# A change to a kernel

A Trainium2 kernel in Tile for eight cores. Each change is traced through the code before it is run; then its result is given, and at the end why.

## The inputs

From the reference program:

~~~python
D_MODEL = 1024
BATCH = 1
SEQ = 256
DEPTH = 2
GRID_W = 64
HEAD_DIM = 64
BRANCH_WIDTH = 512
N_BRANCHES = 4
FOURIER_GROUPS = 8
FOURIER_GROUP_DIM = BRANCH_WIDTH // FOURIER_GROUPS
GQA_Q_HEADS = 8
GQA_KV_HEADS = 2
MLSTM_HEADS = 4
MLSTM_HEAD_DIM = BRANCH_WIDTH // MLSTM_HEADS
MLSTM_CHUNK = 128
DIFF_HEADS = 4
DIFF_QK_DIM = 64
DIFF_V_DIM = 2 * DIFF_QK_DIM
REL_BUCKETS = 32
REL_MAX_DIST = 128
Q_BLOCK = 128
D_FF = 2816
CONV_W = 3
ROPE_BASE = 10000.0
EPS = 1e-6
A_W = BRANCH_WIDTH
B_Q_W = GQA_Q_HEADS * HEAD_DIM
B_KV_W = GQA_KV_HEADS * HEAD_DIM
C_W = BRANCH_WIDTH
C_GATE_W = 4 * MLSTM_HEADS
D_QK_W = DIFF_HEADS * 2 * DIFF_QK_DIM
D_V_W = DIFF_HEADS * DIFF_V_DIM
GATE_W = N_BRANCHES * D_MODEL
SPLIT_WIDTHS = (A_W, B_Q_W, B_KV_W, B_KV_W, C_W, C_W, C_W, C_W, C_GATE_W, D_QK_W, D_QK_W, D_V_W, GATE_W)
IN_WIDTH = A_W + B_Q_W + 2 * B_KV_W + 4 * C_W + C_GATE_W + 2 * D_QK_W + D_V_W + GATE_W
kernel_name = 'hybrid_fourier_gqa_mlstm_diffattn_encoder'
def setup_float32(seed: int = 0) -> dict:
    key = jax.random.key(0)
    ks = jax.random.split(key, 17)
    nrm = lambda k, shape: jax.random.normal(k, shape, F32)
    gate_base = jnp.array([0.0, 3.0, 0.0, 3.0], F32)[None, :, None]
    return {
        'x': nrm(ks[0], (BATCH, SEQ, D_MODEL)),
        'norm_mix_g': 1.0 + 0.02 * nrm(ks[1], (DEPTH, D_MODEL)),
        'w_in': nrm(ks[2], (DEPTH, D_MODEL, IN_WIDTH)) * D_MODEL ** -0.5,
        'mlstm_gate_bias': gate_base + 0.1 * nrm(ks[3], (DEPTH, 4, MLSTM_HEADS)),
        'qk_norm_g': 1.0 + 0.02 * nrm(ks[4], (DEPTH, 2, HEAD_DIM)),
        'mlstm_norm_g': 1.0 + 0.02 * nrm(ks[5], (DEPTH, BRANCH_WIDTH)),
        'diff_lambda': 0.1 * nrm(ks[6], (DEPTH, 4, DIFF_QK_DIM)),
        'diff_norm_g': 1.0 + 0.02 * nrm(ks[7], (DEPTH, DIFF_V_DIM)),
        'rel_bias': 0.5 * nrm(ks[8], (REL_BUCKETS, DIFF_HEADS)),
        'w_branch': nrm(ks[9], (DEPTH, N_BRANCHES, BRANCH_WIDTH, D_MODEL)) * BRANCH_WIDTH ** -0.5,
        'w_out': nrm(ks[10], (DEPTH, D_MODEL, D_MODEL)) * D_MODEL ** -0.5,
        'norm_ffn_g': 1.0 + 0.02 * nrm(ks[11], (DEPTH, D_MODEL)),
        'w_up': nrm(ks[12], (DEPTH, D_MODEL, 2 * D_FF)) * D_MODEL ** -0.5,
        'conv_w': nrm(ks[13], (DEPTH, CONV_W, D_FF)) * CONV_W ** -0.5,
        'conv_b': 0.02 * nrm(ks[14], (DEPTH, D_FF)),
        'w_down': nrm(ks[15], (DEPTH, D_FF, D_MODEL)) * D_FF ** -0.5,
        'final_norm_g': 1.0 + 0.02 * nrm(ks[16], (D_MODEL,)),
    }
def setup_float32(seed=0):
    import zlib
    import numpy as np
    out = dict(_drawn_inputs(seed))
    spreads = {}
    factors = {'qk_norm_g': 8.0,
     'mlstm_norm_g': 6.618,
     'diff_norm_g': 4.496,
     'norm_ffn_g': 2.754,
     'conv_b': 3.888,
     'final_norm_g': 2.871}
    for name, (base, spread) in spreads.items():
        noise = np.random.default_rng([zlib.crc32(name.encode()), seed]).standard_normal(out[name].shape)
        drawn = base * np.exp(spread * noise) if base else spread * noise
        out[name] = __import__('jax').numpy.asarray(drawn.astype(out[name].dtype))
    for name, factor in factors.items():
        out[name] = (out[name] * factor).astype(out[name].dtype)
    return out
def setup_inputs():
    return {k: jnp.asarray(v).astype(jnp.bfloat16) for k, v in setup_float32(0).items()}
~~~

## The kernel

This version passes the check below. Parts that the changes do not touch are left out, as marked.

~~~python
import math
import ml_dtypes
import numpy as np
import concourse.bass as bass
from concourse import mybir
BF = mybir.dt.bfloat16
F32 = mybir.dt.float32
HF = mybir.dt.float16
AF = mybir.ActivationFunctionType
ALU = mybir.AluOpType
AX = mybir.AxisListType
# ... lines 12 to 17 stand in the diff
        "w_branch": (None, None, None, eight),
        "w_out": (None, None, eight),
# ... lines 20 to 23 left out
def _rel_bucket(rel):
# ... lines 25 to 29 left out
        / np.float32(math.log(128 / max_exact)) * np.float32(half - max_exact)
    ).astype(np.int32)
# ... lines 32 to 39 stand in the diff
    ang = 2 * np.pi * np.outer(t, t) / 256.0
    cs, sn = np.cos(ang), np.sin(ang)
# ... lines 42 to 66 left out
        for u, (off, sc) in enumerate([(c * 128, 0.125), (c * 128, 0.125), (0, 1.0), (128, 1.0)]):
# ... lines 68 to 73 left out
    return dict(kb=kb.astype(NB16), kh=kh, hot=hot.astype(NB16))
def kernel(tc, ins, outs):
    nc = tc.nc
    V, S, T, P, D = nc.vector, nc.scalar, nc.tensor, nc.gpsimd, nc.sync
    pid = nc.partition_id()
    vpid = V.partition_id()
    tpid = T.partition_id()
    vc = vpid % 2
# ... lines 82 to 88 left out
    with (
# ... lines 90 to 93 left out
        tc.tile_pool(name="dr", bufs=1, space=bass.MemoryType.DRAM) as dp,
# ... lines 95 to 98 left out
    ):
# ... lines 100 to 103 left out
        X = cp.tile([128, 2, 1024], BF, name="X")
# ... lines 105 to 116 left out
        ones = cp.tile([128, 1], BF, name="ones")
# ... lines 118 to 141 left out
        def load(dst, src, depth=None):
            i = D.dma_start(out=dst, in_=src)
            if depth is not None and len(loads) >= depth:
                tc.add_manual_dep(i.ins, loads[-depth].ins.name,
                                  mybir.DependencyInfo(mybir.DependencyClass.Sync, mybir.DependencyReason.DATA), reason="pace")
            loads.append(i)
        W = [dict() for _ in range(2)]
        def wtile(l, name, shape):
            W[l][name] = wp.tile(shape, BF, name="wu" if name == "wu" else f"{name}{l}")
            return W[l][name]
        def load_cols(dst, l, col, n, depth, split):
            win = ins["w_in"][l].rearrange("(k p) n -> p k n", p=128)
            step = 8 // split
            for k in range(0, 8, step):
                load(dst[:, k:k + step], win[:, k:k + step, bass.ds(col, n)] if not isinstance(col, int) else win[:, k:k + step, col:col + n], depth)
        def load_proj(l, depth, split):
            hh = h * 128
# ... lines 159 to 188 stand in the diff
                load(wo[:, k:k + 4], src[:, k:k + 4], depth)
        def load_ffn(l, depth):
            wu = wtile(l, "wu", [128, 8, 704])
            src = ins["w_up"][l].rearrange("(k p) n -> p k n", p=128)
            for s in range(2):
                for k in range(0, 8, 4):
                    load(wu[:, k:k + 4, s * 352:(s + 1) * 352], src[:, k:k + 4, bass.ds(pid * 352 + s * 2816, 352)], depth)
            wd = wtile(l, "wd", [128, 3, 1024])
# ... lines 197 to 203 stand in the diff
        load_proj(1, 4, 2)
        load_mix(1, 4, 2)
        load_ffn(1, 4)
        def rsq(out_, in_, n):
            P.tensor_tensor(out=out_, in0=in_, in1=mh[:, 0:n], op=ALU.pow)
        mxg = cp.tile([128, 16], F32, name="mxg")
# ... lines 210 to 215 stand in the diff
        hog = cp.tile([128, 2], F32, name="hog")
        dgn = cp.tile([128, 2], F32, name="dgn")
        biasF = cp.tile([128, 256], BF, name="biasF")
        dg = [[[cp.tile([128, 128], BF, name=f"dg{l}{t}{i}") for i in range(3)] for t in range(3)] for l in range(2)]
        lam_init = [0.8 - 0.6 * math.exp(-0.3 * l) for l in range(2)]
        def warm(func):
            j = tp.tile([128, 1], F32, name="warm")
            S.activation(out=j[:], in_=dm[:], func=func)
        def exchange(pay, dst):
            with tc.collective(replica_groups=GROUPS, shared_outs=[dst], sems=1) as cc:
                inc = cc.remote_dma_broadcast_einops(dst, pay, remote_sem=cc.sems[0], repeat="R p f -> S p R f")
                cc.wait_inc(cc.sems[0], inc, acquire=[dst])
        def exchange2(pay, dst, ssq, sdst):
            with tc.collective(replica_groups=GROUPS, shared_outs=[dst, sdst], sems=2) as cc:
                inc = cc.remote_dma_broadcast_einops(dst, pay, remote_sem=cc.sems[0], repeat="R p f -> S p R f")
# ... lines 231 to 249 stand in the diff
                V.tensor_reduce(out=ssq[:], in_=sall[:].rearrange("p r j -> p j r"), axis=AX.X, op=ALU.add)
            ms = ap.tile([128, 2], F32, name="ms")
            V.tensor_scalar(out=ms[:], in0=ssq[:], scalar1=1.0 / 1024, scalar2=EPS, op0=ALU.mult, op1=ALU.add)
# ... lines 253 to 269 stand in the diff
            rsq(ro[:], s2[:], 1)
# ... lines 271 to 286 stand in the diff
            u = st["u"]
            for k in range(8):
                T.matmul(ps, wt[:, k, :], u[:, k, bass.ds(tcc * 128, 128)] if q else u[:, k, :], start=(k == 0), stop=(k == 7))
        def toks(ps, wt, j):
            u = st["u"]
            for k in range(8):
                T.matmul(ps, u[:, k, j * 128:(j + 1) * 128] if j < 2 else u[:, k, bass.ds(tcc * 128, 128)], wt[:, k, :], start=(k == 0), stop=(k == 7))
        def pjt():
            return pj.tile([128, 512], F32, name="j")
# ... lines 296 to 322 stand in the diff
            T.matmul(pcu[:, 0, 1:2], TU, sp[:, 0, 1:2], start=False, stop=True)
# ... lines 324 to 445 stand in the diff
            yield
# ... lines 447 to 510 stand in the diff
            yield
# ... lines 512 to 518 stand in the diff
            py = pb.tile([128, 512], F32, name="b")[:, 0:128]
# ... lines 520 to 533 stand in the diff
            yield
# ... lines 535 to 584 stand in the diff
        T.transpose(ppt, prm[:], ident[0:16, 0:16])
        V.tensor_copy(out=mxg[:], in_=ppt)
        u = ap.tile([128, 8, 256], HF, name="um")
        ssq0 = tp.tile([128, 2], F32, name="ssq0")
        V.memset(ssq0[:], 0.0)
        for g in range(4):
            pt = pj.tile([128, 1024], BF, name="j")[:, 0:512].rearrange("p (a b) -> p a b", a=2)
            for k in range(2):
                kk = g * 2 + k
                for j in range(2):
                    T.transpose(pt[:, k, j * 128:(j + 1) * 128], X[:, j, kk * 128:(kk + 1) * 128], ident)
                if g % 2 == 0 or k == 1:
                    V.tensor_scalar(out=u[:, kk], in0=pt[:, k], scalar1=mxg[:, kk:kk + 1], scalar2=None, op0=ALU.mult)
# ... lines 598 to 602 left out
        V.tensor_copy(out=kf[:, 0:128], in_=kb[:, 0:128])
        V.tensor_copy(out=kf[:, 128:384], in_=kb[:, 768:1024])
        V.memset(ONE, 1.0)
        pt = pc.tile([128, 1024], BF, name="c")[:, 0:256]
        for j in range(2):
            T.transpose(pt[:, j * 128:(j + 1) * 128], X[:, j, bass.ds(tpid * 128, 128)], ident)
        xr = ap.tile([128, 256], F32, name="xr0")
        V.tensor_copy(out=xr[:], in_=pt)
        V.tensor_copy(out=gbf[:].unsqueeze(3), in_=gbias[:].rearrange("p l (g h) -> p l g h", h=4)[:, :, :, bass.ds(vh, 1)])
        warm(AF.Softplus)
        def set_rope(l):
            rg = ropeg[l]
            for u0, gi in ((0, 0), (2, 1)):
                V.tensor_tensor(out=rg[:, u0:u0 + 2, 0, :], in0=rope[:, u0:u0 + 2, 0, :],
                                in1=gb[:, l, gi:gi + 1, :].to_broadcast([128, 2, 64]), op=ALU.mult)
                V.tensor_tensor(out=rg[:, u0:u0 + 2, 1, 0:32], in0=rope[:, u0:u0 + 2, 1, 0:32],
                                in1=gb[:, l, gi:gi + 1, 32:64].to_broadcast([128, 2, 32]), op=ALU.mult)
                V.tensor_tensor(out=rg[:, u0:u0 + 2, 1, 32:64], in0=rope[:, u0:u0 + 2, 1, 32:64],
                                in1=gb[:, l, gi:gi + 1, 0:32].to_broadcast([128, 2, 32]), op=ALU.mult)
# ... lines 622 to 627 stand in the diff
            P.dma_start(out=hbd[:], in_=hbs[:])
            P.dma_start(out=biasF[:], in_=bass.AP(tensor=hbd[:].tensor, offset=hbd[bass.ds(h, 1)].offset, ap=[[1, 128], [1, 256]]))
            yield
            set_rope(0)
# ... lines 632 to 648 stand in the diff
            yield
            ppt = pd.tile([128, 1024], BF, name="d")[:, 0:24]
# ... lines 651 to 653 left out
                V.tensor_copy(out=ccv[0:m, i, :], in_=ppt[0:m, i * 8:(i + 1) * 8])
# ... lines 655 to 660 stand in the diff
                for i in range(3):
# ... lines 662 to 665 left out
        def keep_warm(n):
            ps = pd.tile([128, 512], F32, name="d")
# ... lines 668 to 680 stand in the diff
            warm(AF.Gelu_apprx_tanh)
            MG = ap.tile([128, 8, 256], HF, name="MG")
            exchange(st["acc"][:], MG[:])
            keep_warm(6)
# ... lines 685 to 694 stand in the diff
            _, rc2 = rstd_cols(sall)
            keep_warm(6)
            def up(s, i):
                ps = pjt()[:, 0:256]
                for k in range(8):
# ... lines 700 to 709 stand in the diff
                pcv = pc.tile([128, 512], F32, name="c")[:, 0:256]
# ... lines 711 to 713 left out
                S.activation(out=ge[0:m], in_=pcv[0:m], func=AF.Gelu_apprx_tanh, bias=ccv[0:m, i, 6 + l:7 + l])
                gr = tp.tile([128, 256], F32, name=f"gr{i}")
                V.tensor_tensor(out=gr[0:m], in0=ge[0:m], in1=R2[0:m], op=ALU.mult)
                geR.append(gr)
            def hmul(i):
                V.tensor_tensor(out=hT[0:MM[i], i, :], in0=geR[i][0:MM[i]], in1=lin[i][0:MM[i]], op=ALU.mult)
            lin.append(up(1, 0))
# ... lines 721 to 732 left out
            for i in range(3):
                for g in range(4):
# ... lines 735 to 737 left out
                    if i == 2:
                        if g % 2 == 0:
                            S.copy(out=DP[:, g * 2:g * 2 + 2, :], in_=pds[g])
                        else:
                            V.tensor_copy(out=DP[:, g * 2:g * 2 + 2, :], in_=pds[g])
            DR = ap.tile([128, 8, 256], BF, name="DR")
            with tc.collective(replica_groups=GROUPS, shared_outs=[DR[:]], sems=1) as cc:
                (recv,) = cc.sems
                inc = cc.remote_dma_broadcast_einops(DR[:], DP[:], remote_sem=recv, rearrange="R p S f -> S p R f")
                cc.wait_inc(recv, inc, acquire=[DR[:]])
            keep_warm(6)
            if l == 0:
# ... lines 750 to 759 stand in the diff
                for j in range(2):
                    T.matmul(ps[:, j, :], xr2[:, j * 128:(j + 1) * 128], identf, start=True, stop=False)
                    for k in range(8):
                        T.matmul(ps[:, j, :], DR[:, k, j * 128:(j + 1) * 128], ident, start=False, stop=(k == 7))
                xo = tp.tile([128, 2, 128], BF, name="xo")
                V.tensor_tensor(out=xo[:], in0=ps, in1=gfin[:].unsqueeze(1).to_broadcast([128, 2, 128]), op=ALU.mult)
                sp = tp.tile([128, 2], F32, name="spf")
                jk = tp.tile([128, 2, 128], F32, name="jkf")
                for j in range(2):
                    S.activation(out=jk[:, j, :], in_=ps[:, j, :], func=AF.Square, accum_out=sp[:, j:j + 1])
                FX = ap.tile([128, 8, 256], BF, name="FX")
                sallf = ap.tile([128, 8, 2], F32, name="sallF")
                exchange2(xo[:].rearrange("p a b -> p (a b)"), FX[:], sp[:], sallf[:])
                _, rf = rstd_cols(sallf)
# ... lines 774 to 779 left out
~~~

## The check

Each version is built for the chip and then run in the instruction-level simulator with its race detector on. The run must end, and the outputs must be finite and agree with the reference within bounds. A version can fail by a data race, a semaphore race, a deadlock, NaN or inf, wrong values, a read of memory that it has not written, or a refusal by the build. The simulator fills memory that was never written with NaN and refuses most reads of bytes that still belong to an earlier tile. Tile gives a tile its slot at its first write; tiles of one tag take their slots in the order in which the code first writes them, while other ready work may be reordered; a deadlock over slots is found when the kernel is built. The race detector takes semaphore waits and drains, with what follows from them, as order. Queue order serves between TensorE's matmuls and transposes, except in the row-tile case below; on another engine it does not order a compute instruction's write after an earlier compute instruction's read, whatever the distance. It also counts as data races, when nothing orders them, two engines on one PSUM bank and 32-partition quadrant, reads included; two matmuls from different row tiles of one tiling mode into one bank and quadrant; and two Pool instructions in which different Q7 cores both read or both write the same 16 partitions, the cores being counted from each operand's start partition. A wait on an engine's compute instruction covers its earlier compute instructions. Most reads of SBUF or PSUM bytes last written under another tensor's name are refused, padding included.

## Change 1, to the kernel above

~~~diff
--- before.py
+++ after.py
@@ -12,6 +12,7 @@
 GROUPS = [list(range(8))]
 EPS = 1e-6
 NB16 = ml_dtypes.bfloat16
+LOG=[]
 def input_shard_spec():
     eight = ("core_a", "core_b", "hbm")
     return {
@@ -32,8 +33,8 @@
     large = np.minimum(large, half - 1)
     return np.where(rel > 0, half, 0) + np.where(n < max_exact, n, large)
 ORDER = (
-    "r c c c r s c c c s c b b d s c d c d c b b c c d d b a d c b d a b d a b y s s g g g g m m m m",
-    "r c c c r c c c c b b d c d c d c b b c c d d b a d c b d a b d a b y g g g g m m m m",
+    "sssssssssssrrrrqqqqvvvveeccccccccccccccccccccccccccdddddddddddddddddddbbbbbbbbbbbbbbbbbbbbbbbbaaaaaaxggggggggggggymmmmmmmmmmm",
+    "rrrrqqqqvvvveeccccccccccccccccccccccccccdddddddddddddddddddbbbbbbbbbbbbbbbbbbbbbbbbaaaaaaxggggggggggggymmmmmmmmmmm",
 )
 def _tables():
     t = np.arange(256)
@@ -159,30 +160,26 @@
             kv = h // 2 * 64
             wg = wtile(l, "wg16", [128, 8, 16])
             load_cols(wg[:], l, 3328, 16, depth, 1)
-            wC = wtile(l, "wC", [128, 8, 512])
-            wD = wtile(l, "wD", [128, 8, 384])
-            wB = wtile(l, "wB", [128, 8, 256])
-            wA = wtile(l, "wA", [128, 8, 128])
-            def one(w_, i, off):
-                load_cols(w_[:, :, i * 128:(i + 1) * 128], l, hh + off, 128, depth, split)
-            for i, off in enumerate((1792, 1280, 2816)):
-                one(wC, i, off)
-            one(wB, 0, 512)
-            load_cols(wB[:, :, 128:192], l, kv + 1024, 64, depth, 1)
-            load_cols(wB[:, :, 192:256], l, kv + 1152, 64, depth, 1)
-            for i, off in enumerate((3856, 3344)):
-                one(wD, i, off)
-            one(wC, 3, 2304)
-            one(wD, 2, 4368)
-            one(wA, 0, 0)
+            def one(name, off):
+                load_cols(wtile(l, name, [128, 8, 128])[:], l, hh + off, 128, depth, split)
+            one("Ck", 1792)
+            one("Cq", 1280)
+            one("Co", 2816)
+            one("Bq", 512)
+            kvt = wtile(l, "Bkv", [128, 8, 128])
+            load_cols(kvt[:, :, 0:64], l, kv + 1024, 64, depth, 1)
+            load_cols(kvt[:, :, 64:128], l, kv + 1152, 64, depth, 1)
+            one("Dk", 3856)
+            one("Dq", 3344)
+            one("Cv", 2304)
+            one("Dv", 4368)
+            one("A", 0)
         def load_mix(l, depth, split):
-            wg = wtile(l, "wgate", [128, 8, 512])
             for n in GORD:
-                load_cols(wg[:, :, n * 128:(n + 1) * 128], l, pid * 128 + 4880 + n * 1024, 128, depth, split)
-            wb = wtile(l, "wb", [128, 16, 128])
+                load_cols(wtile(l, f"G{n}", [128, 8, 128])[:], l, pid * 128 + 4880 + n * 1024, 128, depth, split)
             src = ins["w_branch"][l].rearrange("n (k p) m -> p (n k) m", p=128)
             for n in GORD:
-                load(wb[:, n * 4:(n + 1) * 4], src[:, n * 4:(n + 1) * 4], depth)
+                load(wtile(l, f"M{n}", [128, 4, 128])[:], src[:, n * 4:(n + 1) * 4], depth)
             wo = wtile(l, "wo", [128, 8, 128])
             src = ins["w_out"][l].rearrange("(k p) m -> p k m", p=128)
             for k in range(0, 8, 4):
@@ -197,7 +194,7 @@
             for i in range(2):
                 load(wd[:, i], ins["w_down"][l, i * 128:(i + 1) * 128], depth)
             load(wd[0:96, 2], ins["w_down"][l, 256:352], depth)
-        GORD = (2, 0, 3, 1)
+        GORD, YORD = (2, 0, 3, 1), (2, 0, 3, 1)
         load_proj(0, None, 1)
         load_mix(0, 4, 2)
         load_ffn(0, 4)
@@ -210,6 +207,7 @@
         prc = cp.tile([128, 20], F32, name="prc")
         ccv = cp.tile([128, 3, 8], F32, name="ccv")
         gown = cp.tile([128, 4], F32, name="gown")
+        ghalf = cp.tile([128, 2], F32, name="ghalf")
         ropeg = [cp.tile([128, 4, 2, 64], F32, name=f"ropeg{l}") for l in range(2)]
         lam = cp.tile([128, 2], F32, name="lam")
         gbf = cp.tile([128, 2, 4], F32, name="gbf")
@@ -231,19 +229,21 @@
                 cc.wait_inc(cc.sems[0], inc, acquire=[dst])
                 inc = cc.remote_dma_broadcast_einops(sdst, ssq, remote_sem=cc.sems[1], repeat="R p f -> S p R f")
                 cc.wait_inc(cc.sems[1], inc, acquire=[sdst])
-        def send_x(xn, g_own, dst, nm):
+        def send_x(ps, c1, g1, base, baseg, dst, xname, nm):
             pay = tp.tile([128, 256], HF, name="pay")
-            V.tensor_scalar(out=pay[:], in0=xn, scalar1=g_own, scalar2=None, op0=ALU.mult)
+            V.scalar_tensor_tensor(out=pay[:], in0=ps, scalar=g1, in1=baseg, op0=ALU.mult, op1=ALU.add)
+            xn = ap.tile([128, 256], F32, name=xname)
+            V.scalar_tensor_tensor(out=xn[:], in0=ps, scalar=c1, in1=base, op0=ALU.mult, op1=ALU.add)
             sq = tp.tile([128, 256], BF, name="sqs")
-            S.activation(out=sq[:], in_=xn, func=AF.Square)
-            ps = pc.tile([128, 512], F32, name="c")[:, 0:2]
-            for j in range(2):
-                T.matmul(ps[:, j:j + 1], sq[:, j * 128:(j + 1) * 128], ones[:, 0:1], start=True, stop=True)
+            S.activation(out=sq[:], in_=xn[:], func=AF.Square)
+            pq = pc.tile([128, 512], F32, name="c")[:, 0:2]
+            for j in range(2):
+                T.matmul(pq[:, j:j + 1], sq[:, j * 128:(j + 1) * 128], ones[:, 0:1], start=True, stop=True)
             sp = tp.tile([128, 2], F32, name="sp")
-            V.tensor_copy(out=sp[:], in_=ps)
+            V.tensor_copy(out=sp[:], in_=pq)
             sall = ap.tile([128, 8, 2], F32, name="sall" + nm)
             exchange2(pay[:], dst[:], sp[:], sall[:])
-            return sall
+            return xn, sall
         def rstd_cols(sall, ssq=None):
             if ssq is None:
                 ssq = tp.tile([128, 2], F32, name="ssq")
@@ -253,17 +253,16 @@
             rc = ap.tile([128, 2], F32, name="rc")
             rsq(rc[:], ms[:], 2)
             return ms, rc
-        def rstd_rows(rc):
+        def rows_mm(rc):
             ps = pc.tile([128, 512], F32, name="c")[:, 0:256]
             for j in range(2):
                 T.matmul(ps[:, j * 128:(j + 1) * 128], rc[:, j:j + 1].to_broadcast([128, 128]), identf, start=True, stop=True)
-            R = ap.tile([128, 256], F32, name="R")
-            S.copy(out=R[:], in_=ps)
-            return R
+            return ps
         def normed(po, ps_of, nm, post):
             junk = tp.tile([128, 128], F32, name=nm + "jk")
             so = tp.tile([128, 1], F32, name=nm + "so")
             S.activation(out=junk[:], in_=po, func=AF.Square, accum_out=so[:])
+            yield
             s2 = tp.tile([128, 1], F32, name=nm + "s2")
             V.tensor_scalar(out=s2[:], in0=so[:], scalar1=1.0 / 128, scalar2=EPS, op0=ALU.mult, op1=ALU.add)
             ro = tp.tile([128, 1], F32, name=nm + "ro")
@@ -271,16 +270,21 @@
             yield
             ob = tp.tile([128, 128], HF, name=nm + "ob")
             S.activation(out=ob[:], in_=po, func=AF.Copy, scale=ro[:])
+            yield
             pt = ps_of()
             T.transpose(pt, ob[:], identh)
+            yield
             post(pt)
-        def softmax_exp(ps, nm):
-            mx = tp.tile([128, 2], F32, name=nm + "mx")
-            pr = tp.tile([128, 2, 256], HF, name=nm + "p")
+            yield
+        def softmax_exp(pss, nm):
+            mx = [tp.tile([128, 1], F32, name=f"{nm}mx{i}") for i in range(2)]
+            pr = [tp.tile([128, 256], HF, name=f"{nm}p{i}") for i in range(2)]
             sm = tp.tile([128, 2], F32, name=nm + "sm")
             for i in range(2):
-                V.tensor_reduce(out=mx[:, i:i + 1], in_=ps[:, i, :], axis=AX.X, op=ALU.max, negate=True)
-                S.activation(out=pr[:, i, :], in_=ps[:, i, :], func=AF.Exp, bias=mx[:, i:i + 1], accum_out=sm[:, i:i + 1])
+                V.tensor_reduce(out=mx[i][:], in_=pss[i], axis=AX.X, op=ALU.max, negate=True)
+                yield
+                S.activation(out=pr[i][:], in_=pss[i], func=AF.Exp, bias=mx[i][:], accum_out=sm[:, i:i + 1])
+                yield
             return pr, sm
         st = {}
         def feat(ps, wt, q):
@@ -296,27 +300,30 @@
         def gen_r(l):
             st["rc_ms"] = rstd_cols(st.get("sall"), st.pop("ssq", None))
             yield
-            st["R"] = rstd_rows(st["rc_ms"][1])
+            ps = rows_mm(st["rc_ms"][1])
+            yield
+            R = ap.tile([128, 256], F32, name="R")
+            S.copy(out=R[:], in_=ps)
+            st["R"] = R
+            yield
+            warm(AF.Exp)
             yield
         def gen_c(l):
-            wC, wg = W[l]["wC"], W[l]["wg16"]
+            w = W[l]
             psg = pc.tile([128, 512], F32, name="c")[:, 0:32].rearrange("p (j g) -> p j g", j=2)
             for j in range(2):
-                toks(psg[:, j, :], wg[:], j)
+                toks(psg[:, j, :], w["wg16"][:], j)
             yield
             ms, rc = st["rc_ms"]
             gs4 = tp.tile([128, 2, 4], F32, name="gs4")
             for j in range(2):
                 V.scalar_tensor_tensor(out=gs4[:, j, :].unsqueeze(2), in0=psg[:, j, :].rearrange("p (g h) -> p g h", h=4)[:, :, bass.ds(vh, 1)],
                                        scalar=rc[:, j:j + 1], in1=gbf[:, l, :].unsqueeze(2), op0=ALU.mult, op1=ALU.add)
+            yield
             gi = gs4[:].rearrange("p j (d t) -> p t d j", t=2)
             sp = tp.tile([128, 2, 2], F32, name="spl")
             S.activation(out=sp[:], in_=gi[:, 1], func=AF.Softplus, scale=-1.0)
             yield
-            psk = pjt()
-            feat(psk[:, 0:256], wC[:, :, 0:128], False)
-            yield
-            warm(AF.Exp)
             pcu = pc.tile([128, 512], F32, name="c")[:, 0:4].rearrange("p (d j) -> p d j", d=2)
             T.matmul(pcu[:, 0, 0:1], TU, sp[:, 0, 0:1], start=True, stop=True)
             T.matmul(pcu[:, 0, 1:2], ONE, sp[:, 0, 0:1], start=True, stop=False)
@@ -324,122 +331,137 @@
             T.matmul(pcu[:, 1, 0:1], TL, sp[:, 1, 0:1], start=True, stop=False)
             T.matmul(pcu[:, 1, 0:1], ONE, sp[:, 1, 1:2], start=False, stop=True)
             T.matmul(pcu[:, 1, 1:2], TL, sp[:, 1, 1:2], start=True, stop=True)
+            yield
             ac = tp.tile([128, 2, 2], F32, name="ac")
             V.tensor_tensor(out=ac[:], in0=gi[:, 0], in1=pcu, op=ALU.add)
             bq = tp.tile([128, 2], F32, name="bq")
             V.tensor_copy(out=bq[:].unsqueeze(2), in_=pcu[:, :, bass.ds(vc, 1)])
             yield
-            psq = pjt()
-            for i in range(2):
-                feat(psq[:, i * 128:(i + 1) * 128], wC[:, :, 128 + i * 128:256 + i * 128], True)
-            yield
-            R = st["R"]
-            KC = tp.tile([128, 256], HF, name="KC")
-            V.scalar_tensor_tensor(out=KC[:], in0=psk[:, 0:256], scalar=128.0 ** -0.5, in1=R[:], op0=ALU.mult, op1=ALU.mult)
-            QO = tp.tile([128, 2, 128], HF, name="QO")
-            V.tensor_tensor(out=QO[:], in0=psq[:, 0:256].rearrange("p (a b) -> p a b", a=2), in1=R[:, bass.ds(vc * 128, 128)].unsqueeze(1).to_broadcast([128, 2, 128]), op=ALU.mult)
-            yield
             psa = pc.tile([128, 512], F32, name="c")[:].rearrange("p (d s) -> p d s", d=2)
             for d in range(2):
                 for j in range(2):
                     T.matmul(psa[:, d, j * 128:(j + 1) * 128], ac[:, d, j:j + 1].to_broadcast([128, 128]), identf, start=True, stop=True)
-            pqk = pc.tile([128, 512], F32, name="c")[:, 0:256]
-            T.matmul(pqk, QO[:, 0, :], KC[:], start=True, stop=True)
+            yield
             am = tp.tile([128, 2, 256], F32, name="am")
             mx_ = tp.tile([128, 2], F32, name="mx_")
             nm = tp.tile([128, 2], F32, name="nm")
-            wgt = tp.tile([128, 2, 256], F32, name="wgt")
             for i in range(2):
                 V.tensor_tensor_reduce(out=am[:, i, :], in0=psa[:, i, :], in1=MASK[:, i, :], scale=1.0, scalar=0.0,
                                        op0=ALU.add, op1=ALU.max, accum_out=mx_[:, i:i + 1])
+            yield
             V.tensor_scalar(out=nm[:], in0=mx_[:], scalar1=-1.0, scalar2=None, op0=ALU.mult)
-            for i in range(2):
-                S.activation(out=wgt[:, i, :], in_=am[:, i, :], func=AF.Exp, bias=nm[:, i:i + 1])
+            yield
+            wgt = [tp.tile([128, 256], F32, name=f"wgt{i}") for i in range(2)]
+            S.activation(out=wgt[0][:], in_=am[:, 0, :], func=AF.Exp, bias=nm[:, 0:1])
+            yield
+            S.activation(out=wgt[1][:], in_=am[:, 1, :], func=AF.Exp, bias=nm[:, 1:2])
+            yield
             fl = tp.tile([128, 2], F32, name="fl")
             V.tensor_tensor(out=fl[:], in0=nm[:], in1=bq[:], op=ALU.add)
+            yield
             fle = tp.tile([128, 2], F32, name="fle")
             S.activation(out=fle[:], in_=fl[:], func=AF.Exp)
             yield
-            psv = pjt()[:, 0:256].rearrange("p (a b) -> p a b", a=2)
-            for j in range(2):
-                toks(psv[:, j, :], wC[:, :, 384:512], j)
-            VC = tp.tile([128, 2, 128], HF, name="VC")
-            for j in range(2):
-                S.activation(out=VC[:, j, :], in_=psv[:, j, :], func=AF.Copy, scale=rc[:, j:j + 1])
-            so_ = tp.tile([128, 128], F32, name="so_")
-            S.activation(out=so_[:], in_=QO[:, 1, :], func=AF.Tanh, scale=0.5)
+            pqk = pc.tile([128, 512], F32, name="c")[:, 0:256]
+            T.matmul(pqk, st["QO"][:, 0, :], st["KC"][:], start=True, stop=True)
             yield
             tf = tp.tile([128, 2, 256], BF, name="tf")
             den = tp.tile([128, 2], F32, name="den")
             for i in range(2):
-                V.tensor_tensor_reduce(out=tf[:, i, :], in0=pqk, in1=wgt[:, i, :], scale=1.0, scalar=0.0,
+                V.tensor_tensor_reduce(out=tf[:, i, :], in0=pqk, in1=wgt[i][:], scale=1.0, scalar=0.0,
                                        op0=ALU.mult, op1=ALU.add, accum_out=den[:, i:i + 1])
+            yield
             dn = tp.tile([128, 2], F32, name="dn")
             V.scalar_tensor_tensor(out=dn[:], in0=den[:], scalar=-1.0, in1=fle[:], op0=ALU.mult, op1=ALU.max)
+            yield
             V.tensor_tensor(out=dn[:], in0=dn[:], in1=den[:], op=ALU.max)
+            yield
             rd = tp.tile([128, 2], F32, name="rd")
             V.reciprocal(out=rd[:], in_=dn[:])
+            yield
             dC = tp.tile([128, 2, 128], BF, name="dC")
             for i in range(2):
                 V.tensor_scalar(out=dC[:, i, :], in0=ident, scalar1=rd[:, i:i + 1], scalar2=None, op0=ALU.mult)
+            yield
+            pw = pc.tile([128, 512], F32, name="c")[:, 0:256]
+            for j in range(2):
+                for i in range(2):
+                    T.matmul(pw[:, j * 128:(j + 1) * 128], tf[:, i, j * 128:(j + 1) * 128], dC[:, i, :], start=(i == 0), stop=(i == 1))
+            yield
+            wT = tp.tile([128, 2, 128], BF, name="cwT")
+            V.tensor_copy(out=wT[:].rearrange("p a b -> p (a b)"), in_=pw)
+            yield
+            po = pc.tile([128, 512], F32, name="c")[:, 0:128]
+            for j in range(2):
+                T.matmul(po, wT[:, j, :], st["VC"][:, j, :], start=(j == 0), stop=(j == 1))
+            yield
+            yield from normed(po, lambda: pc.tile([128, 1024], HF, name="c")[:, 0:128], "c",
+                              lambda pt: V.tensor_tensor(out=st["yo"][2][:], in0=pt, in1=st["OG"][:], op=ALU.mult))
+        def gen_q(l):
+            w = W[l]
+            psk = pjt()
+            feat(psk[:, 0:256], w["Ck"][:], False)
+            yield
+            KC = tp.tile([128, 256], HF, name="KC")
+            V.scalar_tensor_tensor(out=KC[:], in0=psk[:, 0:256], scalar=128.0 ** -0.5, in1=st["R"][:], op0=ALU.mult, op1=ALU.mult)
+            st["KC"] = KC
+            yield
+            psq = pjt()
+            feat(psq[:, 0:128], w["Cq"][:], True)
+            feat(psq[:, 128:256], w["Co"][:], True)
+            yield
+            QO = tp.tile([128, 2, 128], HF, name="QO")
+            V.tensor_tensor(out=QO[:], in0=psq[:, 0:256].rearrange("p (a b) -> p a b", a=2), in1=st["R"][:, bass.ds(vc * 128, 128)].unsqueeze(1).to_broadcast([128, 2, 128]), op=ALU.mult)
+            st["QO"] = QO
+            yield
+        def gen_v(l):
+            w = W[l]
+            psv = pjt()[:, 0:256].rearrange("p (a b) -> p a b", a=2)
+            for j in range(2):
+                toks(psv[:, j, :], w["Cv"][:], j)
+            yield
+            rc = st["rc_ms"][1]
+            VC = tp.tile([128, 2, 128], HF, name="VC")
+            st["VC"] = VC
+            for j in range(2):
+                S.activation(out=VC[:, j, :], in_=psv[:, j, :], func=AF.Copy, scale=rc[:, j:j + 1])
+            yield
+            so_ = tp.tile([128, 128], F32, name="so_")
+            S.activation(out=so_[:], in_=st["QO"][:, 1, :], func=AF.Tanh, scale=0.5)
+            yield
             OG = tp.tile([128, 128], F32, name="OG")
             V.tensor_scalar(out=OG[:], in0=so_[:], scalar1=1.0, scalar2=hog[:, l:l + 1], op0=ALU.add, op1=ALU.mult)
-            yield
-            pw = pc.tile([128, 512], F32, name="c")[:, 0:256]
-            for j in range(2):
-                for i in range(2):
-                    T.matmul(pw[:, j * 128:(j + 1) * 128], tf[:, i, j * 128:(j + 1) * 128], dC[:, i, :], start=(i == 0), stop=(i == 1))
-            wT = tp.tile([128, 2, 128], BF, name="cwT")
-            V.tensor_copy(out=wT[:].rearrange("p a b -> p (a b)"), in_=pw)
-            yield
-            po = pc.tile([128, 512], F32, name="c")[:, 0:128]
-            for j in range(2):
-                T.matmul(po, wT[:, j, :], VC[:, j, :], start=(j == 0), stop=(j == 1))
-            yield from normed(po, lambda: pc.tile([128, 1024], HF, name="c")[:, 0:128], "c",
-                              lambda pt: V.tensor_tensor(out=st["yo"][2][:], in0=pt, in1=OG[:], op=ALU.mult))
+            st["OG"] = OG
             yield
         def gen_y():
             with tc.collective(replica_groups=GROUPS, shared_outs=[y[:] for y in st["Y"]], sems=4) as cc:
-                for i, n in enumerate(GORD):
+                for i, n in enumerate(YORD):
                     inc = cc.remote_dma_broadcast_einops(st["Y"][n][:], st["yo"][n][:], remote_sem=cc.sems[i], repeat="R p f -> S p R f")
                     cc.wait_inc(cc.sems[i], inc, acquire=[st["Y"][n][:]])
             yield
         def gen_d(l):
-            wD = W[l]["wD"]
-            ms, rc = None, None
+            w = W[l]
             psk = pjt()
-            feat(psk[:, 0:256], wD[:, :, 0:128], False)
-            feat(psk[:, 256:384], wD[:, :, 128:256], True)
-            yield
-            ms, rc = st["rc_ms"]
+            feat(psk[:, 0:256], w["Dk"][:], False)
+            yield
+            feat(psk[:, 256:384], w["Dq"][:], True)
+            yield
             R = st["R"]
             KD = tp.tile([128, 256], HF, name="KD")
             V.scalar_tensor_tensor(out=KD[:], in0=psk[:, 0:256], scalar=0.125, in1=R[:], op0=ALU.mult, op1=ALU.mult)
+            yield
             QD = tp.tile([128, 128], HF, name="QD")
             V.tensor_tensor(out=QD[:], in0=psk[:, 256:384], in1=R[:, bass.ds(vc * 128, 128)], op=ALU.mult)
             yield
-            ps = pd.tile([128, 512], F32, name="d")[:].rearrange("p (a b) -> p a b", a=2)
-            ps2 = pjt()[:, 0:256]
-            pss = [ps[:, 0, :], ps2]
+            pss = [pd.tile([128, 512], F32, name="d")[:, 0:256], pjt()[:, 0:256]]
             for m in range(2):
                 T.matmul(pss[m], J, biasF[:], start=True, stop=False)
                 T.matmul(pss[m], QD[m * 64:(m + 1) * 64, :], KD[m * 64:(m + 1) * 64, :], start=False, stop=True)
-            mx = tp.tile([128, 2], F32, name="dmx")
-            pr = tp.tile([128, 2, 256], HF, name="dp")
-            sm = tp.tile([128, 2], F32, name="dsm")
-            for i in range(2):
-                V.tensor_reduce(out=mx[:, i:i + 1], in_=pss[i], axis=AX.X, op=ALU.max, negate=True)
-                S.activation(out=pr[:, i, :], in_=pss[i], func=AF.Exp, bias=mx[:, i:i + 1], accum_out=sm[:, i:i + 1])
-            yield
-            psv = pjt()[:, 0:256].rearrange("p (a b) -> p a b", a=2)
-            for j in range(2):
-                toks(psv[:, j, :], wD[:, :, 256:384], j)
-            VD = tp.tile([128, 2, 128], HF, name="VD")
-            for j in range(2):
-                S.activation(out=VD[:, j, :], in_=psv[:, j, :], func=AF.Copy, scale=rc[:, j:j + 1])
-            yield
+            yield
+            pr, sm = yield from softmax_exp(pss, "d")
             ri = tp.tile([128, 2], F32, name="dri")
             V.reciprocal(out=ri[:], in_=sm[:])
+            yield
             dD = tp.tile([128, 2, 128], HF, name="dD")
             V.tensor_scalar(out=dD[:, 0, :], in0=identh, scalar1=ri[:, 0:1], scalar2=None, op0=ALU.mult)
             V.tensor_scalar(out=dD[:, 1, :], in0=identh, scalar1=ri[:, 1:2], scalar2=lam[:, l:l + 1], op0=ALU.mult, op1=ALU.mult)
@@ -447,64 +469,86 @@
             pw = pd.tile([128, 512], F32, name="d")[:, 0:256]
             for j in range(2):
                 for i in range(2):
-                    T.matmul(pw[:, j * 128:(j + 1) * 128], pr[:, i, j * 128:(j + 1) * 128], dD[:, i, :], start=(i == 0), stop=(i == 1))
+                    T.matmul(pw[:, j * 128:(j + 1) * 128], pr[i][:, j * 128:(j + 1) * 128], dD[:, i, :], start=(i == 0), stop=(i == 1))
+            yield
             wT = tp.tile([128, 2, 128], HF, name="dwT")
             S.copy(out=wT[:].rearrange("p a b -> p (a b)"), in_=pw)
             yield
             po = pd.tile([128, 512], F32, name="d")[:, 0:128]
             for j in range(2):
-                T.matmul(po, wT[:, j, :], VD[:, j, :], start=(j == 0), stop=(j == 1))
+                T.matmul(po, wT[:, j, :], st["VD"][:, j, :], start=(j == 0), stop=(j == 1))
+            yield
             yield from normed(po, lambda: pd.tile([128, 1024], HF, name="d")[:, 0:128], "d",
                               lambda pt: V.tensor_scalar(out=st["yo"][3][:], in0=pt, scalar1=dgn[:, l:l + 1], scalar2=None, op0=ALU.mult))
+        def gen_e(l):
+            psv = pjt()[:, 0:256].rearrange("p (a b) -> p a b", a=2)
+            for j in range(2):
+                toks(psv[:, j, :], W[l]["Dv"][:], j)
+            yield
+            rc = st["rc_ms"][1]
+            VD = tp.tile([128, 2, 128], HF, name="VD")
+            st["VD"] = VD
+            for j in range(2):
+                S.activation(out=VD[:, j, :], in_=psv[:, j, :], func=AF.Copy, scale=rc[:, j:j + 1])
             yield
         def gen_b(l):
-            wB = W[l]["wB"]
+            w = W[l]
             ps = pb.tile([128, 512], F32, name="b")
             qk = ps[:, 0:256].rearrange("p (a b) -> p a b", a=4)
             kv = ps[:, 128:384].rearrange("p (t j b) -> p j t b", t=2, j=2)
-            toks(ps[:, 0:128], wB[:, :, 0:128], 2)
-            for j in range(2):
-                toks(kv[:, j], wB[:, :, 128:256], j)
+            toks(ps[:, 0:128], w["Bq"][:], 2)
+            yield
+            for j in range(2):
+                toks(kv[:, j], w["Bkv"][:], j)
+            yield
+            sq = tp.tile([128, 4, 64], F32, name="sq")
+            S.activation(out=sq[:], in_=qk, func=AF.Square)
             yield
             ms, rc = st["rc_ms"]
             em = tp.tile([128, 4], F32, name="em")
             V.tensor_scalar(out=em[:, 0:2], in0=ms[:, bass.ds(vc, 1)].to_broadcast([128, 2]), scalar1=EPS, scalar2=None, op0=ALU.mult)
             V.tensor_scalar(out=em[:, 2:4], in0=ms[:], scalar1=EPS, scalar2=None, op0=ALU.mult)
-            sq = tp.tile([128, 4, 64], F32, name="sq")
-            S.activation(out=sq[:], in_=qk, func=AF.Square)
+            yield
             rg = ropeg[l]
             ss = tp.tile([128, 4], F32, name="ss")
             V.tensor_reduce(out=ss[:], in_=sq[:], axis=AX.X, op=ALU.add)
+            yield
             s2 = tp.tile([128, 4], F32, name="ss2")
             V.scalar_tensor_tensor(out=s2[:], in0=ss[:], scalar=1.0 / 64, in1=em[:], op0=ALU.mult, op1=ALU.add)
             rs = tp.tile([128, 4], F32, name="rs")
             rsq(rs[:], s2[:], 4)
+            yield
             ra = tp.tile([128, 4, 64], F32, name="ra")
             V.tensor_tensor(out=ra[:], in0=qk, in1=rg[:, :, 0, :], op=ALU.mult)
+            yield
             rb2 = tp.tile([128, 4, 64], F32, name="rb2")
             V.tensor_tensor(out=rb2[:, :, 0:32], in0=qk[:, :, 32:64], in1=rg[:, :, 1, 0:32], op=ALU.mult)
             V.tensor_tensor(out=rb2[:, :, 32:64], in0=qk[:, :, 0:32], in1=rg[:, :, 1, 32:64], op=ALU.mult)
+            yield
             VB = tp.tile([128, 2, 64], HF, name="VB")
             for j in range(2):
                 S.activation(out=VB[:, j, :], in_=ps[:, 256 + j * 64:320 + j * 64], func=AF.Copy, scale=rc[:, j:j + 1])
             yield
             V.tensor_tensor(out=ra[:], in0=ra[:], in1=rb2[:], op=ALU.add)
+            yield
             qkb = tp.tile([128, 4, 64], HF, name="qkb")
             V.tensor_tensor(out=qkb[:], in0=ra[:], in1=rs[:].unsqueeze(2).to_broadcast([128, 4, 64]), op=ALU.mult)
             yield
             pt = pb.tile([64, 1024], HF, name="b")[:, 0:512].rearrange("p (a b) -> p a b", a=4)
             for i in range(4):
                 T.transpose(pt[:, i, :], qkb[:, i, :], identh)
+            yield
             qkT = tp.tile([64, 4, 128], HF, name="qkT")
             V.tensor_copy(out=qkT[:], in_=pt)
             yield
-            pss = pb.tile([128, 512], F32, name="b")[:].rearrange("p (a b) -> p a b", a=2)
-            for i in range(2):
-                T.matmul(pss[:, i, :], qkT[:, i, :], qkT[:, 2:4, :], start=True, stop=True)
-            pr, sm = softmax_exp(pss, "b")
-            yield
+            pss = [pb.tile([128, 512], F32, name="b")[:, 0:256], pjt()[:, 0:256]]
+            for i in range(2):
+                T.matmul(pss[i], qkT[:, i, :], qkT[:, 2:4, :], start=True, stop=True)
+            yield
+            pr, sm = yield from softmax_exp(pss, "b")
             ri = tp.tile([128, 2], F32, name="bri")
             V.reciprocal(out=ri[:], in_=sm[:])
+            yield
             dB = tp.tile([128, 2, 128], HF, name="dB")
             for i in range(2):
                 V.tensor_scalar(out=dB[:, i, :], in0=identh, scalar1=ri[:, i:i + 1], scalar2=None, op0=ALU.mult)
@@ -512,7 +556,8 @@
             pw = pb.tile([128, 512], F32, name="b")
             for i in range(2):
                 for j in range(2):
-                    T.matmul(pw[:, (i * 2 + j) * 128:(i * 2 + j + 1) * 128], pr[:, i, j * 128:(j + 1) * 128], dB[:, i, :], start=True, stop=True)
+                    T.matmul(pw[:, (i * 2 + j) * 128:(i * 2 + j + 1) * 128], pr[i][:, j * 128:(j + 1) * 128], dB[:, i, :], start=True, stop=True)
+            yield
             pT = tp.tile([128, 4, 128], HF, name="pT")
             S.copy(out=pT[:].rearrange("p a b -> p (a b)"), in_=pw[:])
             yield
@@ -520,14 +565,15 @@
             for i in range(2):
                 for j in range(2):
                     T.matmul(py[i * 64:(i + 1) * 64, :], VB[:, j, :], pT[:, i * 2 + j, :], start=(j == 0), stop=(j == 1))
+            yield
             S.copy(out=st["yo"][1][:], in_=py)
             yield
         def gen_a(l):
-            wA = W[l]["wA"]
             ps = pjt()[:, 0:256].rearrange("p (a b) -> p a b", a=2)
             for j in range(2):
-                toks(ps[:, j, :], wA[:], j)
-            ms, rc = st["rc_ms"]
+                toks(ps[:, j, :], W[l]["A"][:], j)
+            yield
+            rc = st["rc_ms"][1]
             A_ = tp.tile([128, 2, 128], HF, name="A_")
             for j in range(2):
                 S.activation(out=A_[:, j, :], in_=ps[:, j, :], func=AF.Copy, scale=rc[:, j:j + 1])
@@ -535,50 +581,54 @@
             ps = pjt()[:, 0:256]
             for j in range(2):
                 T.matmul(ps, A_[:, j, :], CS[:, j, :], start=(j == 0), stop=(j == 1))
+            yield
             p1 = tp.tile([128, 256], HF, name="p1")
             S.copy(out=p1[:], in_=ps)
             yield
             ps = pjt()[:, 0:128]
             T.matmul(ps, CD, p1[:, 0:128], start=True, stop=False)
             T.matmul(ps, SD, p1[:, 128:256], start=False, stop=True)
+            yield
             S.copy(out=st["yo"][0][:], in_=ps)
             yield
         def gen_g(l):
-            wg = W[l]["wgate"]
-            th = ap.tile([128, 4, 256], HF, name="th")
-            st["th"] = th
+            st["th"] = [ap.tile([128, 256], HF, name=f"th{n}") for n in range(4)]
             for n in GORD:
                 ps = pjt()[:, 0:256]
-                feat(ps, wg[:, :, n * 128:(n + 1) * 128], False)
+                feat(ps, W[l][f"G{n}"][:], False)
+                yield
                 gs = tp.tile([128, 256], F32, name="gs", bufs=2)
                 V.tensor_tensor(out=gs[:], in0=ps, in1=st["R"][:], op=ALU.mult)
-                S.activation(out=th[:, n, :], in_=gs[:], func=AF.Tanh, scale=0.5)
                 yield
+                S.activation(out=st["th"][n][:], in_=gs[:], func=AF.Tanh, scale=0.5)
+                yield
+        def gen_x(l):
+            xg = tp.tile([128, 256], F32, name="xg")
+            V.tensor_scalar(out=xg[:], in0=st["xr"][:], scalar1=gown[:, 2 + l:3 + l], scalar2=None, op0=ALU.mult)
+            st["xg"] = xg
+            yield
         def gen_m(l):
-            wb = W[l]["wb"]
             acc = None
-            for q, n in enumerate(GORD):
+            for q, n in enumerate(YORD):
                 ps = pjt()[:, 0:256]
                 for k in range(4):
-                    T.matmul(ps, wb[:, n * 4 + k, :], st["Y"][n][:, 2 * k:2 * k + 2, :], start=(k == 0), stop=(k == 3))
+                    T.matmul(ps, W[l][f"M{n}"][:, k, :], st["Y"][n][:, 2 * k:2 * k + 2, :], start=(k == 0), stop=(k == 3))
+                yield
                 pr_ = tp.tile([128, 256], F32, name="gbp", bufs=2)
-                V.scalar_tensor_tensor(out=pr_[:], in0=st["th"][:, n, :], scalar=1.0, in1=ps, op0=ALU.add, op1=ALU.mult)
+                V.scalar_tensor_tensor(out=pr_[:], in0=st["th"][n][:], scalar=1.0, in1=ps, op0=ALU.add, op1=ALU.mult)
+                yield
                 if acc is None:
                     acc = pr_
                 else:
                     nacc = tp.tile([128, 256], HF if q == 3 else F32, name="mgb" if q == 3 else "acc", bufs=2)
                     V.tensor_tensor(out=nacc[:], in0=acc[:], in1=pr_[:], op=ALU.add)
                     acc = nacc
+                    yield
                 st["acc"] = acc
-                yield
         def run(order, **gens):
             g = dict(gens)
-            for k in order.split():
-                if k in g:
-                    next(g[k], None)
-            for k, x in g.items():
-                for _ in x:
-                    pass
+            for k in order:
+                n0=len(nc.cur_bb.bb.instructions); next(g[k]); ii=list(nc.cur_bb.bb.instructions); LOG.append((order is ORDER[1],k,[(i.name,str(i.engine),type(i).__name__) for i in ii[n0:]]))
         ctx = tc.manual_schedule(engines={ET.PE, ET.Activation, ET.DVE})
         ctx.__enter__()
         ppt = pc.tile([128, 1024], BF, name="c")[:, 0:16]
@@ -622,6 +672,7 @@
         def gen_setup():
             hb = pd.tile([128, 512], F32, name="d")[0:4, 0:384]
             T.matmul(hb, rb[:], hot[:], start=True, stop=True)
+            yield
             hbs = tp.tile([4, 384], BF, name="hbs")
             V.tensor_copy(out=hbs[:], in_=hb)
             hbd = dp.tile([4, 384], BF, name="hbd")
@@ -632,17 +683,21 @@
             yield
             ppt = pd.tile([128, 1024], BF, name="d")[:, 0:20]
             T.transpose(ppt, prx[:], ident[0:20, 0:20])
+            yield
             V.tensor_copy(out=prc[:], in_=ppt)
             V.tensor_scalar(out=hog[:], in0=prc[:, 16:18], scalar1=0.5, scalar2=None, op0=ALU.mult)
             for l in range(2):
                 V.tensor_scalar(out=dgn[:, l:l + 1], in0=prc[:, 18 + l:19 + l], scalar1=1.0 - lam_init[l], scalar2=None, op0=ALU.mult)
+            yield
             lamp = tp.tile([128, 4, 64], F32, name="lamp")
             lv = lamt[:].rearrange("p l (a b) d -> p (l a) b d", b=2)
             V.tensor_tensor(out=lamp[:], in0=lv[:, :, 0, :], in1=lv[:, :, 1, :], op=ALU.mult)
             lams = tp.tile([128, 4], F32, name="lams")
             V.tensor_reduce(out=lams[:], in_=lamp[:], axis=AX.X, op=ALU.add)
+            yield
             lame = tp.tile([128, 4], F32, name="lame")
             S.activation(out=lame[:], in_=lams[:], func=AF.Exp)
+            yield
             for l in range(2):
                 V.scalar_tensor_tensor(out=lam[:, l:l + 1], in0=lame[:, 2 * l + 1:2 * l + 2], scalar=-lam_init[l],
                                        in1=lame[:, 2 * l:2 * l + 1], op0=ALU.add, op1=ALU.subtract)
@@ -655,6 +710,8 @@
             for i in range(2):
                 V.tensor_copy(out=gown[:, i:i + 1], in_=mxg[:, bass.ds(vpid + i * 8, 1)])
                 V.tensor_copy(out=gown[:, 2 + i:3 + i], in_=prc[:, bass.ds(vpid + i * 8, 1)])
+            V.tensor_scalar(out=ghalf[:], in0=gown[:, 2:4], scalar1=0.5, scalar2=None, op0=ALU.mult)
+            yield
             set_rope(1)
             yield
             for l in range(2):
@@ -668,13 +725,15 @@
             for _ in range(n):
                 T.matmul(ps[:], ident, kb[:, 256:768], start=True, stop=True)
         st["ssq"] = ssq0
+        st["xr"] = xr
         for l in range(2):
             w = W[l]
             L = str(l)
             st["u"] = u
             st["Y"] = [ap.tile([128, 8, 128], HF, name=f"Y{n}") for n in range(4)]
             st["yo"] = [ap.tile([128, 128], HF, name=f"yo{n}") for n in range(4)]
-            gens = dict(r=gen_r(l), c=gen_c(l), d=gen_d(l), b=gen_b(l), a=gen_a(l), g=gen_g(l), m=gen_m(l), y=gen_y())
+            gens = dict(r=gen_r(l), c=gen_c(l), q=gen_q(l), v=gen_v(l), d=gen_d(l), e=gen_e(l), b=gen_b(l), a=gen_a(l),
+                        g=gen_g(l), x=gen_x(l), m=gen_m(l), y=gen_y())
             if l == 0:
                 gens["s"] = gen_setup()
             run(ORDER[l], **gens)
@@ -685,10 +744,8 @@
             ps = pjt()[:, 0:256]
             for k in range(8):
                 T.matmul(ps, w["wo"][:, k, :], MG[:, k, :], start=(k == 0), stop=(k == 7))
-            xr2 = ap.tile([128, 256], F32, name="xr2" + L)
-            V.scalar_tensor_tensor(out=xr2[:], in0=ps, scalar=0.5, in1=xr[:], op0=ALU.mult, op1=ALU.add)
             v = ap.tile([128, 8, 256], HF, name="vf")
-            sall = send_x(xr2[:], gown[:, 2 + l:3 + l], v, "f")
+            xr2, sall = send_x(ps, 0.5, ghalf[:, l:l + 1], st["xr"][:], st["xg"][:], v, "xr2" + L, "f")
             wu, wd = w["wu"], w["wd"]
             MM = [128, 128, 96]
             hT = ap.tile([128, 3, 256], BF, name="hT")
@@ -700,10 +757,15 @@
                     T.matmul(ps[0:MM[i]], wu[:, k, s * 352 + i * 128:s * 352 + i * 128 + MM[i]], v[:, k, :], start=(k == 0), stop=(k == 7))
                 return ps
             pa_ = [up(0, 0), up(0, 1)]
-            R2 = rstd_rows(rc2)
+            psr = rows_mm(rc2)
+            R2 = ap.tile([128, 256], F32, name="R")
+            S.copy(out=R2[:], in_=psr)
             pa_.append(up(0, 2))
             for i in range(3):
                 V.tensor_tensor(out=AL[i][0:MM[i], 2:258], in0=pa_[i][0:MM[i]], in1=R2[0:MM[i]], op=ALU.mult)
+            if l == 0:
+                xg2 = tp.tile([128, 256], F32, name="xg")
+                V.tensor_scalar(out=xg2[:], in0=xr2[:], scalar1=gown[:, 1:2], scalar2=None, op0=ALU.mult)
             geR, lin = [], []
             def conv(i):
                 m = MM[i]
@@ -750,10 +812,8 @@
                 ps = pjt()[:, 0:256]
                 for k in range(8):
                     T.matmul(ps, ident, DR[:, k, :], start=(k == 0), stop=(k == 7))
-                xr = ap.tile([128, 256], F32, name="xr1")
-                V.tensor_tensor(out=xr[:], in0=ps, in1=xr2[:], op=ALU.add)
                 u = ap.tile([128, 8, 256], HF, name="um")
-                st["sall"] = send_x(xr[:], gown[:, 1:2], u, "m")
+                st["xr"], st["sall"] = send_x(ps, 1.0, gown[:, 1:2], xr2[:], xg2[:], u, "xr1", "m")
                 keep_warm(6)
             else:
                 ps = pjt()[:, 0:256].rearrange("p (a b) -> p a b", a=2)
~~~

### Trace

1. The diff, in order.
- `LOG=[]`: a Python list, no device state.
- `ORDER`: one letter per step, in runs. Layer 0 has s11 r4 q4 v4 e2 c26 d19 b24 a6 x1 g12 y1 m11. Layer 1 is the same without s.
- `load_proj`, `load_mix`: weight tiles split into Ck, Cq, Co, Cv, Bq, Bkv, Dk, Dq, Dv, A, G0-3 and M0-3.
- `YORD`: equals `GORD`. `ghalf` is [128,2] F32.
- `send_x`: takes the PSUM tile and forms pay and xn with two fused ops.
- `rows_mm`: returns PSUM; the callers copy it to `R`.
- `normed`, `softmax_exp`: more yields; `mx` and `pr` are split per index.
- gen_q, gen_v, gen_e and gen_x are new. The other generators but gen_y get more yields, and `th` is split in four.
- gen_m: the common last `yield` goes away and one appears inside the `else`.
- `run`: plain `next(g[k])`, and the loop that drained every generator is removed.
- gen_setup: yields and `ghalf`. The FFN part gets `xg2`, `st["xr"]` and fused residuals.

2. Weight splits. wC held 4×128 columns (k, q, o, v), now four [128,8,128] tiles. wB 256 becomes Bq 128 + Bkv 128, wD 384 becomes three tiles, and wA becomes A. wgate 512 becomes four, and wb 16×128 becomes four of 4×128. The bytes per partition are the same sums. The offsets 1792, 1280, 2816, 2304, 512, 3856, 3344, 4368 and 0 are kept. Each tile is loaded under its own name before use. This closes.

3. `send_x` arithmetic. For the first call, pay = ps·ghalf + xg. With ghalf = 0.5·gown[2+l] and xg = xr·gown[2+l], this is gown·(0.5·ps + xr), and xn = 0.5·ps + xr. For the second call, pay = ps·g + xr2·g with g = gown[:,1:2], and xn = ps + xr2. Each op has one PSUM tensor and one SBUF tensor; the Trainium skill (PSUM page) allows VectorE one tensor input from PSUM. `ghalf` is written in gen_setup, whose run of s ends before x. This closes.

4. Can a generator read state not yet made? The order is s, r, q, v, e, c, d, b, a, x, g, y, m. q reads `st["R"]` from r. v reads `st["QO"]` from q. c reads KC, QO, VC and OG. d reads VD from e. m reads Y after y and `th` after g. All exist first, and runs do not interleave, so PSUM tags c, d, b and j are taken and left in code order. No slot cycle shows.

5. Does any letter count exceed the yields, which would raise StopIteration?
- r: statistics, rows, R, warm = 4. q: 4. v: 4. e: 2. x: 1. y: 1.
- c: psg, gs4, sp, pcu, bq, psa, am, nm, wgt0, wgt1, fl, fle, pqk, tf, dn, max, rd, dC, pw, wT, po = 21, plus 5 from `normed` = 26.
- d: Dk, Dq, KD, QD, scores = 5, softmax 4 gives 9, ri 10, dD 11, pw 12, wT 13, po 14, `normed` 5 gives 19.
- b: 14 up to the scores, softmax gives 18, then ri, dB, pw, pT, py, yo give 24.
- a: 6. g: 3×4 = 12.
- s: ten yields are printed; the tail after the `dg` loop is left out, so its eleventh cannot be counted.
The printed counts all match; no excess.

6. Is any work left after a generator's last yield? Without the drain loop, such work never runs. c, d, b, a, g, q, v, e, r, x and y end on `yield`, so nothing is lost there. gen_m is different:
~~~python
acc = nacc
yield
st["acc"] = acc
~~~
By hand: q=0 yields twice (1, 2), then sets acc = pr_. Call 3 first runs `st["acc"] = acc` for q=0, then issues q=1's matmuls. q=1 yields 3, 4, 5. Call 6 resumes after the yield, stores q=1's sum and starts q=2. q=2 yields 6, 7, 8. Call 9 stores q=2's sum and starts q=3. q=3 yields 9, 10, 11. Call 11 issues the final add into "mgb", sets the local acc, and stops at the yield.

7. Does a twelfth call happen? The string has 11 m, and `run` ends after it. A twelfth would raise StopIteration anyway. So the last `st["acc"] = acc` never executes. `st["acc"]` still names q=2's tile.

8. What is that tile? `nacc = tp.tile([128, 256], HF if q == 3 else F32, name="mgb" if q == 3 else "acc", bufs=2)` with q=2 gives F32, name "acc". It holds branches 2, 0 and 3; branch 1 is missing. "acc" has two slots and only two tiles per layer, so its contents are still valid at the read and the fault is not a stale slot.

9. The consumer is `exchange(st["acc"][:], MG[:])` with `MG = ap.tile([128, 8, 256], HF, ...)`. The payload has 256 F32 elements, 1024 bytes per partition. Each rank's slice of MG is 256 HF elements, 512 bytes. The source and destination dtypes differ. Every other printed payload matches its destination: pay HF to HF, sp F32 to sall F32, yo HF to Y HF, xo BF to FX BF, DP to DR. The old q=3 tile was HF for the same match. The Trainium skill (DMA page) says a cast in a DMA needs SWDGE and that this is enforced at build time; it does not say what a remote broadcast accepts. If a cast were performed, the merge would lack branch 1 in both layers, and the values would be far off.

10. Remaining places. `xg` in the tp pool is written by gen_x, read in the first `send_x`, rewritten as `xg2` and read in the second; Tile orders those. `LOG` only reads instruction names.

11. Weighing. The stale `st["acc"]` is certain on every schedule. It is met first at the build, where an F32 payload is offered to an HF destination through a remote DMA. The forecast is that the builder refuses the unequal dtypes or sizes. Should it accept and cast, wrong values would follow from the missing branch. No race or deadlock was found ahead of it.

Verdict before the run: the build refuses it (chance of passing: 4 in 100).

### Result

The version was refused by the build.

~~~text
ValueError: dtype mismatch: dt.float32 → dt.float16
~~~

## Trying a fix

Steps 6 to 9 found this: `dt.float32` is the "acc" tile that `st["acc"]` still names, `dt.float16` is `MG`. The yield added before `st["acc"] = acc` set it off. The sum must be published before the yield; the other printed generators end on theirs.

~~~diff
--- before.py
+++ after.py
@@ -624,6 +624,6 @@
                     V.tensor_tensor(out=nacc[:], in0=acc[:], in1=pr_[:], op=ALU.add)
                     acc = nacc
+                    st["acc"] = acc
                     yield
-                st["acc"] = acc
         def run(order, **gens):
             g = dict(gens)
~~~

Call 11 now stores the float16 "mgb" tile before it stops, so `exchange` gets all four branches in the dtype of `MG`. The yields stay at eleven and no tile or instruction is added, so counts and space are unchanged. The first layer's run reached `exchange` without StopIteration, so its eleventh s exists. What remains is a fault that the refusal hid, in the FFN residual lines or in left-out lines; none shows in the print. Chance of passing: 88 in 100.

The patched version passed the check.

The pass confirms that the refused payload was the one behind `st["acc"]`, and that eleven `m` calls now publish the full sum. The patch cures the fault for the check, adds no order and gives up nothing of the change. A twelfth `m` step with `next(g[k], None)`, or the restored drain loop, would also have run the assignment. The patched version was not run on a chip.

## Why change 1 failed

The deciding rule is generator order in the code: a statement after the last `yield` reached never executes. Before the change, `st["acc"] = acc` stood ahead of the loop's common `yield`, and the drain loop in `run` ran any remainder. The change took away both protections: it put a `yield` ahead of the assignment and dropped the drain. The dtype rule comes from the message.

On a chip. The build refuses this version, so no program exists and nothing reaches a chip.

The trace in hindsight. Steps 6 to 9 decided it. Recounted, the yields of r, q, v, e, c, d, b, a, g, x, y and m agree with `ORDER`. Step 9 lists `DP` to `DR` as a matching pair although the dtype of `DP` is not printed; the patched version passes with that exchange unchanged, so it is not the refused pair. Step 5 left the eleventh yield of `gen_setup` open because its tail is left out; the patched version passes with the same string and generator, which settles that doubt. Step 9 left open whether a remote broadcast would cast, and step 11 allowed for "unequal dtypes or sizes"; the message settles both as a dtype refusal. The missing branch 1 is the same fault, so the patch cures that too; its numeric effect was not run. Step 10 says that `LOG` only reads instruction names; the line in `run` also records each instruction's engine and type, which does not bear on the result.

To carry over. When generators are advanced an exact number of times and the drain loop is removed, count the yields and look for statements after the last one reached. Then check which tile, with which dtype, each state entry still names at its consumer.
